# A change to a kernel

A Trainium2 kernel in raw Bass. Each change is traced through the code before it is run; then its result is given, and at the end why.

## The inputs

From the reference program:

~~~python
D_MODEL = 2048
BATCH = 1
SEQ = 256
DEPTH = 2
N_META = 16
N_A = DEPTH // 2
N_B = DEPTH - N_A
HG_KDIM = 128
HG_HEADS = D_MODEL // HG_KDIM
HG_FDIM = HG_HEADS * HG_KDIM
HG_VDIM = D_MODEL // HG_HEADS
CHUNK = 64
FOX_HEADS = 16
FOX_HDIM = D_MODEL // FOX_HEADS
Q_BLOCK = 128
EPS = 1e-6
MASK_VALUE = -1e30
DEPTH_2 = 1
D_MIX = D_MODEL
CONV_CH = D_MIX // 2
HEAD_DIM = 64
N_Q_HEADS = (D_MIX - CONV_CH) // HEAD_DIM
N_KV_HEADS = 2
GQA_GROUP = N_Q_HEADS // N_KV_HEADS
ATTN_CH = N_Q_HEADS * HEAD_DIM
KV_CH = N_KV_HEADS * HEAD_DIM
IN_COLS = 2 * CONV_CH + ATTN_CH + 2 * KV_CH
CONV_K = 31
WINDOW = 128
BLOCK = 128
ROT_DIM = HEAD_DIM // 4
ROPE_THETA = 500000.0
N_KEYS = 128
N_EXPERTS = N_KEYS * N_KEYS
PEER_HEADS = 8
PEER_KEY_DIM = 256
PEER_HALF = PEER_KEY_DIM // 2
PEER_TOPK = 16
PEER_CHUNK = 128
_drawn_inputs = setup_inputs
def setup_inputs(seed=0):
    out = dict(first_inputs(seed))
    for name, value in second_inputs(seed + 1).items():
        if name != "x":
            out[name + "_2"] = value
    return out
def setup_inputs(seed=0):
    import zlib
    import numpy as np
    out = dict(_drawn_inputs(seed))
    spreads = {}
    factors = {'gamma_lb': 3.989,
     'a_out_norm': 2.921,
     'kv_norm': 5.494,
     'fox_b_f': 3.08,
     'fox_k_norm': 7.097,
     'b_norm': 5.394,
     'b_q_norm': 7.122,
     'norm1_g_2': 9.299,
     'conv_ln_g_2': 28.96,
     'conv_ln_b_2': 30.04,
     'q_norm_g_2': 31.841,
     'k_norm_g_2': 32.836,
     'attn_sinks_2': 57.656,
     'norm2_g_2': 21.488,
     'b_in_2': 8.0,
     'conv_dw_b_2': 8.0}
    for name, (base, spread) in spreads.items():
        noise = np.random.default_rng([zlib.crc32(name.encode()), seed]).standard_normal(out[name].shape)
        drawn = base * np.exp(spread * noise) if base else spread * noise
        out[name] = __import__('jax').numpy.asarray(drawn.astype(out[name].dtype))
    for name, factor in factors.items():
        out[name] = (out[name] * factor).astype(out[name].dtype)
    return out
~~~

## The kernel

This version passes the check below. Parts that the changes do not touch are left out, as marked.

~~~python
from contextlib import ExitStack
import numpy as np
import concourse.bass as bass
from concourse import mybir
ALU = mybir.AluOpType
ACT = mybir.ActivationFunctionType
F32 = mybir.dt.float32
F32R = mybir.dt.float32r
BF16 = mybir.dt.bfloat16
U32 = mybir.dt.uint32
I32 = mybir.dt.int32
AX_X = mybir.AxisListType.X
P = 128
D = 2048
KT = D // P
META = 16
SEQ = 256
L = META + SEQ
# ... lines 19 to 21 left out
CH = 64
NCH = SEQ // CH
MID = CH // 2 - 1
CONV_T = 8
# ... lines 26 to 31 left out
T_HGRN = 0
T_AOUT = T_HGRN + 4 * HEADS
T_KV = T_AOUT + KT
T_FORGET = T_KV + 2 * HEADS
T_QZ = T_FORGET + 1
T_BOUT = T_QZ + 2 * HEADS
T_CONV = T_BOUT + KT
T_SWK = T_CONV + 2 * CONV_T
T_SWV = T_SWK + 1
T_SWQ = T_SWV + 1
T_WOUT = T_SWQ + 8
# ... lines 43 to 49 stand in the diff
N_UP = (SEG - EARLY, SEG)
UP_AT = (EARLY, 0)
UP_BEFORE = (0, SEG - EARLY)
T_U = [TILES, TILES + N_UP[0] + SEG]
# ... lines 54 to 59 stand in the diff
                  ("k_norm", HEADS), ("b_norm", KT), ("q_norm", HEADS), ("norm1", KT), ("b_in", 26),
                  ("conv_w", CONV_T * TAPS), ("conv_b", CONV_T), ("ln_g", CONV_T), ("ln_b", CONV_T),
                  ("swq_g", 1), ("swk_g", 1), ("norm2", KT), ("b_f", 1), ("sinks", 16)):
# ... lines 63 to 65 left out
CONSTS = {}
# ... lines 67 to 77 left out
def constants():
    c = np.zeros((P, N_CONSTS), np.float32)
    def put(name, a):
        at, n = CONSTS[name]
# ... lines 82 to 88 left out
    for base in (0, HD):
# ... lines 90 to 122 left out
def static(v):
    return isinstance(v, int)
def need(eng, sem, value):
    if not static(value) or value > 0:
        eng.wait_ge(sem, value)
def within(i, n):
    return not static(i) or 0 <= i < n
class Chain:
    def __init__(self, eng, sem):
        self.eng, self.sem, self.base, self.n = eng, sem, 0, 0
# ... lines 133 to 136 left out
    def run(self, body, full, count, tail):
        for i in range(full + 1):
            before = self.n
            body(i)
        per = self.n - before
        total = self.base + self.n
        with self.eng.Fori(full + 1, count) as i:
            self.base, self.n = total + (i - (full + 1)) * per, 0
            body(i)
            assert self.n == per
        self.base, self.n = total + (count - full - 1) * per, 0
        for i in range(count, count + tail):
            body(i)
class Named:
    pass
class Tile:
    def __init__(self, base, i, s, turn=4):
# ... lines 154 to 163 stand in the diff
        return t
def build(nc, hT_in, params_in, consts_in, masks_in, pos_in, keys_in, w_in, u_in, v_in, out):
    with ExitStack() as ctx:
        def sem(name):
            return ctx.enter_context(nc.semaphore(name))
        def tensor(stack, name, shape, dt=F32, **kw):
            return stack.enter_context(nc.sbuf_tensor(name, shape, dt, **kw))
        params = tensor(ctx, "params", [P, N_PARAMS])
        consts = tensor(ctx, "consts", [P, N_CONSTS])
        rinv = tensor(ctx, "rinv", [P, L])
# ... lines 174 to 188 left out
        hT = tensor(ctx, "hT", [P, KT, L])
        with ExitStack() as st:
# ... lines 191 to 198 stand in the diff
        with ExitStack() as st:
            (g.qr, g.fr, g.vr, g.zr, g.qs, g.fg, g.kk, g.zs, g.sq_q, g.sq_f, g.sq_z, g.logf, g.cum, g.dmid, g.dlast,
             g.e_mid, g.e_nmid, g.e_cum, g.e_last, g.qi, g.ki, g.qe, g.ks, g.osq, g.lnv, g.rn, g.on, g.mm) = (
                tensor(st, "g_" + name, [P, L]) for name in ("qr", "fr", "vr", "zr", "qs", "fg", "kk", "zs", "sq_q",
                                                             "sq_f", "sq_z", "logf", "cum", "dmid", "dlast", "e_mid",
                                                             "e_nmid", "e_cum", "e_last", "qi", "ki", "qe", "ks",
                                                             "osq", "lnv", "rn", "on", "mm"))
# ... lines 206 to 265 left out
        e.gates = tensor(ctx, "e_gates", [P, 3, SEQ, 2], BF16)
        e.iota = tensor(ctx, "e_iota", [P, SUBKEYS], BF16)
        SPREAD_BYTES = STEP * (SUBKEYS + 4 * SEG)
        with ExitStack() as st:
            e.row = tensor(st, "e_row", [P, 2, STEP, SUBKEYS], BF16)
# ... lines 271 to 285 stand in the diff
            r.keys = tensor(st, "r_keys", [P, 2 * PEER_HEADS, P])
            r.qT = tensor(st, "r_qT", [P, SEQ])
# ... lines 288 to 299 left out
        def par(name, j=0, n=1, rows=P):
            at = PARAMS[name][0]
            return params[0:rows, bass.ds(at + j, n)]
        def con(name, rows=P):
            at, n = CONSTS[name]
# ... lines 305 to 315 left out
        def at3(t, j, cols=slice(None)):
            return t[:, bass.ds(j, 1), cols]
        def one3(ap):
            return ap.rearrange("p (a n) -> p a n", a=1)
# ... lines 320 to 322 left out
        w_lo_done = [sem("w_lo_done0"), sem("w_lo_done1")]
        halves_done = sem("halves_done")
        evacuated = sem("evacuated")
        x_hi_done = sem("x_hi_done")
        x_split = sem("x_split")
# ... lines 328 to 337 left out
        cols_all, cols_q = slice(0, L), slice(META, L)
        block = ctx.enter_context(nc.Block())
        def split_hi(act, t):
            act.wait_ge(w_loaded[t.q], 16 * t.m + 16)
            for half in range(2):
                need(act, halves_done, 2 * t.n + half - 3 if not static(t.n) or t.n not in RESUMED else 2 * T_CONV)
                act.activation(whi[:, (2 * t.q + half) % 4, :], raw[:, t.q, half * 1024:(half + 1) * 1024],
                               ACT.Copy).then_inc(w_hi_done, 1)
        def split_lo(eng, t, half):
            eng.wait_ge(w_hi_done, 2 * t.k + half + 1)
            slot, at = (2 * t.q + half) % 4, slice(half * 1024, (half + 1) * 1024)
            eng.tensor_tensor(wlo[:, t.q, at], raw[:, t.q, at], whi[:, slot, :].bitcast(F32),
                              ALU.subtract).then_inc(w_lo_done[half], 1)
        def project(te, t, x, cols, skipped=0, ps=None):
# ... lines 352 to 354 left out
            for half in range(2):
                te.wait_ge(w_lo_done[half], t.k + 1)
                if static(t.n) and t.n in FIRST:
                    te.wait_ge(x_split, SPLITS[t.n] - (8 if half == 0 else 0))
                slot = (2 * t.q + half) % 4
                for k in range(8):
                    kk = half * 8 + k
                    hi, lo = whi[:, slot, k * P:(k + 1) * P], wlo[:, t.q, kk * P:(kk + 1) * P]
                    te.matmul(ps, hi, x[0][:, kk, cols], start=(kk == 0), stop=False)
# ... lines 364 to 370 stand in the diff
            ps = bank[t.q % 2][:, 0:n]
            for kk in range(KT):
                last = te.matmul(ps, raw[:, t.q, kk * P:(kk + 1) * P], x[:, kk, 0:n], start=(kk == 0),
                                 stop=(kk == KT - 1))
                if kk % 8 == 7:
                    last.then_inc(halves_done, 1)
        def landed(eng, t):
            eng.wait_ge(halves_done, 2 * t.n + 2)
        def proj_ps(t, n):
            return bank[t.q % 2][:, 0:n]
        SUM = bank[2]
        def out_steps(base, i, s):
# ... lines 383 to 415 stand in the diff
            def body(i):
                for s in range(4):
                    j, t = out_steps(base, i, s)
                    if splits_next(base, j):
                        split_hi(act, t.next())
                    if within(j - 1, KT):
                        act.wait_ge(evacuated, t.n)
# ... lines 423 to 426 left out
                        else:
                            act.activation(at3(y[0], j - 1, slice(0, n)), at3(hT, j - 1, cols), ACT.Copy,
                                           scale=par(gain, j - 1)).then_inc(x_hi_done, 1)
# ... lines 430 to 441 left out
        def out_vector(ve, ch, spec, halves):
            base, _, cols, gain, y, nroot = spec
            n = cols.stop - cols.start
            def body(i):
                for s in range(4):
                    j, t = out_steps(base, i, s)
                    if within(j - 1, KT):
# ... lines 449 to 455 stand in the diff
                        ve.wait_ge(x_hi_done, SPLITS[base] + j)
                        ve.scalar_tensor_tensor(at3(y[1], j - 1, slice(0, n)), at3(hT, j - 1, cols),
                                                par(gain, j - 1), at3(y[0], j - 1, slice(0, n)).bitcast(F32),
                                                ALU.mult, ALU.subtract).then_inc(x_split, 1)
                    if within(j - 1, KT):
# ... lines 461 to 465 left out
                            ins = ve.tensor_tensor(root[:, 0:n], root[:, 0:n], sq2[:, (s - 1) % 2, 0:n], ALU.add)
# ... lines 467 to 474 stand in the diff
        ROOT_AFTER = {T_AOUT: 2, T_BOUT: 3, T_WOUT: 4}
        def out_pool(po, ch, spec, halves):
            base = spec[0]
            def body(i):
                for s in range(4):
# ... lines 480 to 490 stand in the diff
        fg_done = sem("fg_done")
# ... lines 492 to 519 left out
        def hgrn_tensor(te, ch):
# ... lines 521 to 528 left out
            def body(h):
# ... lines 530 to 544 left out
                if within(p, HEADS):
# ... lines 546 to 551 left out
                    for c_ in range(NCH + 1):
                        cs, rows, _ = span(c_)
# ... lines 554 to 579 left out
                if within(p, HEADS):
                    te.wait_ge(states_done, h)
                    for c_ in range(1, NCH + 1):
                        cs, _, _ = span(c_)
# ... lines 584 to 648 left out
        def hgrn_vector(ve, ch):
# ... lines 650 to 671 left out
            def body(h):
# ... lines 673 to 727 left out
                if within(p, HEADS):
                    ve.wait_ge(ds_done, h)
                    ch.link(ve.tensor_copy(g.state[:, 0, :], B_DS[:, 0:P]))
                    for c_ in range(1, NCH):
                        end = META + CH * c_ - 1
# ... lines 733 to 741 left out
            def body(h):
                for s in range(4):
                    split_lo(po, Tile(T_HGRN, h, s).next(), 1)
# ... lines 745 to 752 left out
            def body(i):
                for u in range(2):
                    h = 2 * i + u
                    if within(h, HEADS):
                        project(te, Tile(T_KV, i, 2 * u), xa, cols_all)
                        project(te, Tile(T_KV, i, 2 * u + 1), xa, cols_all)
                        te.wait_ge(ksq_done, h + 1)
                        need(te, krn_done, h)
                        if static(h) and h == 0:
                            te.wait_ge(root_done, 2)
                        te.matmul(SUM[:, 0:L], con("ones"), f.ksq[:], start=True, stop=True).then_inc(ksum_done, 1)
# ... lines 764 to 839 left out
            def body(i):
                for s in range(4):
                    split_lo(po, Tile(T_KV, i, s).next(), 1)
# ... lines 843 to 1018 left out
            def body(i):
                for s in range(4):
                    t = Tile(T_CONV, i, s)
                    if static(t.n) and t.n == T_CONV:
                        te.wait_ge(xn1_done, KT)
                    project_fp32(te, t, xn1, SEQ)
            ch.run(body, 0, CONV_T // 2, 0)
        def conv_scalar(act, ch):
            def body(i):
                for u in range(2):
                    j = 2 * i + u
                    if within(j - 1, CONV_T):
                        act.wait_ge(evacuated, Tile(T_CONV, i, 2 * u).n)
                        need(act, hconv_done, j - 1)
                        act.activation(c.sg[:], c.gr[:], ACT.Sigmoid, bias=par("b_in", CONV_T + j - 1))\
                            .then_inc(csig_done, 1)
                    if within(j - 1, CONV_T):
                        side_products(act, j)
# ... lines 1037 to 1104 left out
            def body(i):
                for s in range(4):
                    if s % 2 and within(2 * i + s // 2 - 1, CONV_T):
                        side_sum(po, 2 * i + s // 2)
            ch.run(body, 1, CONV_T // 2, 0)
        NQ = 8
        NSLOT = 2 + NQ
        S = Named()
# ... lines 1113 to 1119 left out
        B_RO, B_SA, B_SB, B_TA, B_TB = bank[3], bank[4], bank[5], bank[6], bank[7]
        B_SCS, B_TR = (B_SA, B_SB), (B_TA, B_TB)
        half_p = (slice(0, HD), slice(HD, P))
        def swa_tensor(te, ch):
            for s in range(NSLOT + 6):
# ... lines 1125 to 1165 left out
                if 0 <= j < NQ:
# ... lines 1167 to 1171 left out
                    te.matmul(B_RO[:, 0:SEQ], c.mask[:, MASK_S:MASK_S + P], c.qn[:], start=True, stop=True).then_inc(S.q_rot, 1)
# ... lines 1173 to 1183 left out
                if 0 <= j < NQ:
# ... lines 1185 to 1189 left out
                            last = te.transpose(B_TR[hh][:, n * P:(n + 1) * P], c.pr[hh][:, n * P:(n + 1) * P],
                                                con("ident"))
# ... lines 1192 to 1197 stand in the diff
                    act.activation(c.sg[:], c.gr[:], ACT.Sigmoid, bias=par("b_in", 2 * CONV_T - 1))\
                        .then_inc(csig_done, 1)
                    side_products(act, CONV_T)
                    act.wait_ge(S.table, 1)
                    act.activation(c.sin[:], c.t1[:], ACT.Sin)
                    act.activation(c.cos[:], c.mm[:], ACT.Sin).then_inc(S.table, 1)
                if s == 1:
                    act.wait_ge(evacuated, T_SWK + 1)
                    act.activation(c.k1[:], c.kr[:], ACT.Identity, bias=par("b_in", 24))
                    act.activation(c.ksq[:], c.kr[:], ACT.Square, bias=par("b_in", 24)).then_inc(S.k_bias, 1)
                if s == 2:
                    act.wait_ge(evacuated, T_SWK + 2)
# ... lines 1210 to 1213 left out
                if s == 3:
                    act.wait_ge(S.mean, 1)
                    act.activation(c.mu[:], B_TB[:, 0:SEQ], ACT.Copy, scale=1.0 / (CONV_T * P)).then_inc(S.mu, 1)
# ... lines 1217 to 1224 left out
                if s == 5:
                    act.wait_ge(S.var, CONV_T)
# ... lines 1227 to 1232 stand in the diff
                    need(act, S.o, j)
                    for hh in range(2):
                        last = act.activation(c.pt[hh][:], B_TR[hh][:, 0:3 * P].rearrange("p (a b) -> p a b", a=3),
                                              ACT.Copy)
# ... lines 1237 to 1243 left out
                if 0 <= j < NQ:
                    act.wait_ge(evacuated, T_SWQ + j + 1)
# ... lines 1246 to 1249 left out
                if s - 1 in CONV_SLOTS:
                    act.wait_ge(S.soft, CONV_SLOTS.index(s - 1) + 1)
                    act.activation(c.csig[:], c.gr[:], ACT.Exp, scale=-1.0).then_inc(S.csig, 1)
# ... lines 1253 to 1261 left out
                if s in CONV_SLOTS:
                    k = CONV_SLOTS.index(s)
# ... lines 1264 to 1271 stand in the diff
                    tp = Tile(T_CONV, 0, 2 * CONV_T - 1)
                    landed(ve, tp)
                    ve.wait_ge(csig_done, CONV_T - 1)
                    ve.tensor_tensor(c.gr[:], proj_ps(tp, SEQ), rinv[:, 0:SEQ], ALU.mult).then_inc(evacuated, 1)
# ... lines 1276 to 1286 left out
                    ve.tensor_scalar(c.mm[:], c.t1[:], 0.5, None, ALU.mult).then_inc(S.table, 1)
                    conv_steps(ve, ch, CONV_T // 2, 0, True)
                if s == 1:
                    landed(ve, Tile(T_SWK, 0, 0))
                    ve.tensor_tensor(c.kr[:], proj_ps(Tile(T_SWK, 0, 0), SEQ), rinv[:, 0:SEQ], ALU.mult)\
                        .then_inc(evacuated, 1)
# ... lines 1293 to 1296 left out
                if s == 2:
                    landed(ve, Tile(T_SWV, 0, 0))
                    ve.tensor_tensor(c.vr[:], proj_ps(Tile(T_SWV, 0, 0), SEQ), rinv[:, 0:SEQ], ALU.mult)\
                        .then_inc(evacuated, 1)
# ... lines 1301 to 1305 left out
                if 0 <= j < NQ:
                    tq = Tile(T_SWQ, 0, j)
# ... lines 1308 to 1313 stand in the diff
                    ve.scalar_tensor_tensor(c.gr[:], c.cys[k % 2], -1.0, c.ar[:], ALU.mult, ALU.max)\
                        .then_inc(S.soft, 1)
                if s in CONV_SLOTS:
                    k = CONV_SLOTS.index(s)
# ... lines 1318 to 1321 left out
                    ve.tensor_scalar(c.ct[:], c.cys[k % 2], -40.0, None, ALU.max).then_inc(S.ct, 1)
# ... lines 1323 to 1333 left out
                if s == 3:
# ... lines 1335 to 1337 left out
                    ve.tensor_tensor(c.cv[:], c.cv[:], one3(c.mu[:]).broadcast_to([P, CONV_T, SEQ]),
                                     ALU.subtract).then_inc(S.cen, 1)
# ... lines 1340 to 1346 stand in the diff
                    need(ve, S.tr, j)
                    for hh in range(2):
# ... lines 1349 to 1370 left out
                                                None, ALU.mult)
                    last.then_inc(S.pr, 1)
# ... lines 1373 to 1379 stand in the diff
            ve.tensor_tensor(dst[:], dst[:], c.t1[:], ALU.add).then_inc(done, 1)
        S.q_f_k = sem("s_k_f")
        c.csqs = [c.csq[:], c.acc[:]]
        c.cys = [c.cy[:], c.sg[:]]
# ... lines 1384 to 1389 stand in the diff
        (R.sub, R.top, R.soft) = (
            sem("r_" + name) for name in ("sub", "top", "soft"))
        B_SUB = (bank[3], bank[4])
        R_BANKS = (0, 1, 5, 6)
# ... lines 1394 to 1403 left out
        def route_tensor(te, ch):
            te.wait_ge(rinv_done, 3)
            te.wait_ge(evacuated, T_PEERQ)
            def body(i):
                for s in range(TURN):
                    t, p = route_tile(i, s), s % HEAD
                    project(te, t, xb, slice(0, SEQ), skipped=2, ps=route_ps(t.q))
                    if p - 1 in KEY_AT:
                        w = KEY_AT.index(p - 1)
                        j = 2 * head_of(i, s) + w
                        te.wait_ge(evacuated, t.n)
                        need(te, R.top, j - 1)
                        for n in range(2):
                            last = te.matmul(one3(B_SUB[w][:, n * P:(n + 1) * P]),
                                             r.qT[:, n * P:(n + 1) * P], at3(r.keys, j), start=True, stop=True)
                        last.then_inc(R.sub, 1)
            ch.run(body, 0, 4, 0)
        def keep(act, t, h, p):
            u = 4 * h + UP_KEPT[p]
            act.wait_ge(evacuated, t.n + 1)
            lone(act)
            act.activation(at3(e.coef, u), one3(e.hid[:, UP_KEPT[p] % 2, :]), ACT.Gelu).then_inc(kept, 1)
        def route_scalar(act, ch):
            def body(i):
                for s in range(TURN):
                    split_hi(act, route_tile(i, s).next())
                    if s and (s - 1) % HEAD in UP_KEPT:
                        keep(act, route_tile(i, s - 1), head_of(i, s - 1), (s - 1) % HEAD)
                    if s == 0 and (not static(i) or i):
                        keep(act, route_tile(i - 1, TURN - 1), head_of(i - 1, TURN - 1), HEAD - 1)
# ... lines 1434 to 1440 left out
        def route_vector(ve, ch):
# ... lines 1442 to 1472 left out
            def evacuate(t, h, p):
# ... lines 1474 to 1480 left out
                ve.tensor_tensor(dst, route_ps(t.q), rinv[:, 0:SEQ], ALU.mult).then_inc(evacuated, 1)
# ... lines 1482 to 1486 left out
            def body(i):
                for s in range(TURN):
# ... lines 1489 to 1504 left out
                        sub_top(h, 1)
# ... lines 1506 to 1512 stand in the diff
            positions()
            split_lo(ve, Tile(T_U[0], 0, 1).next(), 0)
            gather(PEER_HEADS - 1, 0)
            split_lo(ve, Tile(T_U[0], 0, 2).next(), 0)
# ... lines 1517 to 1532 left out
        def top8(ve, ch, src, val, idx, tile=None):
# ... lines 1534 to 1551 left out
            def body(i):
                for s in range(TURN):
                    split_lo(po, route_tile(i, s).next(), 1)
# ... lines 1555 to 1557 left out
        spread, spread_in = sem("spread"), sem("spread_in")
        gelu_done, coef_done = sem("gelu_done"), sem("coef_done")
        coef_hi_done, coef_split = sem("coef_hi_done"), sem("coef_split")
        flushed, stored = sem("flushed"), sem("stored")
        STEPS = SEQ // STEP
# ... lines 1563 to 1570 left out
        def slots_scalar(act, ch):
            act.wait_ge(slots_tr, 1)
            for w in range(2):
                act.activation(e.slots[:, w, :, :],
# ... lines 1575 to 1598 stand in the diff
            need(te, spread_in, at - 1)
            if g_ and q < 2:
                te.wait_ge(flushed, 8 * (g_ - 1) + FLUSHED_AT[3 + b] + 1)
# ... lines 1602 to 1605 left out
            last.then_inc(spread, 1)
        def up_project(te, t, ps):
            for half in range(2):
                te.wait_ge(w_lo_done[half], t.k + 1)
                slot = (2 * t.q + half) % 4
                for k in range(8):
                    kk = half * 8 + k
                    hi, lo = whi[:, slot, k * P:(k + 1) * P], wlo[:, t.q, kk * P:(kk + 1) * P]
                    te.matmul(ps, hi, xb[0][:, kk, 0:SEQ], start=(kk == 0), stop=False)
                    te.matmul(ps, hi, xb[1][:, kk, 0:SEQ], start=False, stop=False)
# ... lines 1616 to 1639 stand in the diff
            if g_ == 0:
                act.wait_ge(multiplied, q + 1)
            else:
                act.wait_ge(spread, q + g_ * STEPS + 1)
            act.activation(e.coef[:, first:SEG, q * STEP:(q + 1) * STEP],
                           S_BANKS[q % 2][:].rearrange("p (c e) -> p e c", c=STEP)[:, first:SEG, :], ACT.Copy)\
                .then_inc(spread_in, 1)
        def multiply_kept(ve, q):
            ve.wait_ge(spread, q + 1)
            if q == 0:
                ve.wait_ge(kept, EARLY)
# ... lines 1651 to 1672 stand in the diff
                    if within(j, N_UP[g_]):
                        split_hi(act, t.next())
                    act.wait_ge(evacuated, t.n - g_ * SEG)
                    need(act, coef_done, j - 2 + UP_BEFORE[g_])
                    act.activation(e.act[:, (s + 1) % 2, :], e.hid[:, (s + 1) % 2, :], ACT.Gelu)\
# ... lines 1678 to 1684 stand in the diff
            b, at = q % 2, q + g_ * STEPS
            now = slice(q * STEP, (q + 1) * STEP)
            if g_ == 0 and q >= 2:
                multiply_kept(ve, q - 2)
            else:
                need(ve, spread, at - 1)
            ve.tensor_tensor(pairs(e.one[:, b, :, :]), keys(g_ * SEG, SEG), per_token(e.slots[:, 1, now, :], SEG),
                             ALU.is_equal).then_inc(one_set, 1)
            ve.tensor_tensor(pairs(e.row[:, b, :, :]), keys(0, SUBKEYS), per_token(e.slots[:, 0, now, :], SUBKEYS),
                             ALU.is_equal)
            ve.wait_ge(one_set, at + 1)
            for w in range(3):
                last = ve.tensor_tensor(pairs(e.col[:, b, w, :, :]), pairs(e.one[:, b, :, :]),
                                        per_token(e.gates[:, w, now, :], SEG), ALU.mult)
            last.then_inc(cols_set, 1)
# ... lines 1700 to 1705 left out
        def gate_parts(ve, ch):
# ... lines 1707 to 1712 left out
            ch.link(ve.tensor_tensor(e.rest[:, 1, :], e.rest[:, 0, :], e.gates[:, 1, :, 0], ALU.subtract))
            ch.link(ve.tensor_copy(e.gates[:, 2, :, :], twice(e.rest[:, 1, :])))
        def both_lo(ve, t):
# ... lines 1716 to 1764 stand in the diff
                    ve.wait_ge(gelu_done, j + UP_BEFORE[g_])
                    k = UP_AT[g_] + j - 1
                    ve.tensor_tensor(at3(e.coef, k), one3(e.act[:, (s + 1) % 2, :]), at3(e.coef, k),
# ... lines 1768 to 1774 stand in the diff
            return not static(i) or t.n < TILES_ALL
        def down_tensor(te, ch, g_):
            te.wait_ge(evacuated, T_V[g_] - g_ * SEG)
# ... lines 1778 to 1780 left out
            def body(i):
                for s in range(4):
                    j, t = 4 * i + s, Tile(T_V[g_], i, s)
                    te.wait_ge(coef_split, j + 1 + g_ * SEG)
                    final = static(j) and j == SEG - 1
                    for half in range(2):
                        te.wait_ge(w_lo_done[half], t.k + 1)
# ... lines 1788 to 1796 left out
                        last.then_inc(halves_done, 1)
            ch.run(body, 0, SEG // 4 - 1, 1)
        def down_scalar(act, ch, g_):
            def coef_hi(j, b):
                act.activation(one3(e.coef_hi[:, b, :]), at3(e.coef, j), ACT.Copy).then_inc(coef_hi_done, 1)
            act.wait_ge(coef_done, UP_BEFORE[g_] + N_UP[g_])
            coef_hi(0, 0)
            def body(i):
                for s in range(4):
                    j, t = 4 * i + s, Tile(T_V[g_], i, s)
                    if within_all(t.next(), i):
                        split_hi(act, t.next())
                    if within(j + 1, SEG):
                        act.wait_ge(halves_done, 2 * t.n)
                        lone(act)
                        coef_hi(j + 1, (s + 1) % 2)
            ch.run(body, 0, SEG // 4 - 1, 1)
        def down_vector(ve, ch, g_):
            def coef_lo(j, b):
# ... lines 1816 to 1819 left out
            def body(i):
                for s in range(4):
                    j, t = 4 * i + s, Tile(T_V[g_], i, s)
                    if within_all(t.next(), i):
                        both_lo(ve, t.next())
                    if within(j + 1, SEG):
                        coef_lo(j + 1, (s + 1) % 2)
# ... lines 1827 to 1835 left out
        def _(sp):
# ... lines 1837 to 1874 left out
        def _(te):
# ... lines 1876 to 1891 left out
        def _(act):
# ... lines 1893 to 1904 left out
            act.wait_ge(S.m, NQ)
            act.wait_ge(S.cm, CONV_T)
# ... lines 1907 to 1913 left out
        def _(ve):
# ... lines 1915 to 1921 left out
            out_vector(ve, ch, OUT[1], (0,))
# ... lines 1923 to 1929 stand in the diff
                down_vector(ve, ch, g_)
            flush(ve, SEGS - 1)
        @block.gpsimd
        def _(po):
            ch = Chain(po, pool_chain)
            hgrn_pool(po, ch)
            out_pool(po, ch, OUT[0], (1,))
            kv_pool(po, ch)
            qz_pool(po, ch)
# ... lines 1939 to 1945 stand in the diff
def kernel(**inputs):
# ... lines 1947 to 1977 left out
    def put(name, v):
        at, n = PARAMS[name]
# ... lines 1980 to 2014 left out
~~~

## The check

Each version is built for the chip and then run in the instruction-level simulator with its race detector on. The run must end, and the outputs must be finite and agree with the reference within bounds. A version can fail by a data race, a semaphore race, a deadlock, NaN or inf, wrong values, a read of memory that it has not written, or a refusal by the build. The simulator fills memory that was never written with NaN and refuses most reads of bytes that still belong to an earlier tile.

## Change 1, to the kernel above

~~~diff
--- before.py
+++ after.py
@@ -43,7 +43,7 @@
 T_PEERQ = T_WOUT + KT
 EARLY = 32
 TILES = T_PEERQ + 2 * PEER_HEADS + EARLY
-NATIVE = T_PEERQ - T_CONV
+NATIVE = T_WOUT - T_CONV
 SUBKEYS = 128
 SEGS = 2
 SEG = SUBKEYS // SEGS
@@ -54,6 +54,7 @@
 T_V = [T_U[g] + N_UP[g] for g in range(SEGS)]
 TILES_ALL = T_V[1] + SEG
 STEP = 8
+N_ACT = 18
 PARAMS = {}
 _at = 0
 for _name, _n in (("a_norm", KT), ("gamma0", KT), ("gamma1", KT), ("a_out_norm", HEADS), ("kv_norm", KT),
@@ -154,10 +155,10 @@
         self.q = (base + s) % 4
         self.m = i * (turn // 4) + (base + s) // 4
         self.n = 4 * self.m + self.q
-        self.k = self.n - (NATIVE if base >= T_PEERQ else 0)
+        self.k = self.n - (NATIVE if base >= T_WOUT else 0)
     def next(self):
         t = Tile.__new__(Tile)
-        t.k = T_CONV if static(self.n) and self.n == T_PEERQ - 1 else self.k + 1
+        t.k = T_CONV if static(self.n) and self.n == T_WOUT - 1 else self.k + 1
         t.q = (self.q + 1) % 4
         t.m = self.m + (self.q == 3)
         t.n = self.n + 1
@@ -191,8 +192,6 @@
             xn1 = tensor(st, "xn1", [P, KT, SEQ])
         xb = (tensor(ctx, "xb_hi", [P, KT, L], F32R), tensor(ctx, "xb_lo", [P, KT, L], F32R))
         innermost = ExitStack()
-        with ExitStack() as st:
-            xn2 = tensor(st, "xn2", [P, KT, SEQ])
         xa = (tensor(innermost, "xa_hi", [P, KT, L], F32R), tensor(innermost, "xa_lo", [P, KT, L], F32R))
         bank = [ctx.enter_context(nc.psum_tensor(f"bank{i}", [P, 512], F32)) for i in range(8)]
         g = Named()
@@ -271,15 +270,15 @@
             e.one = tensor(st, "e_one", [P, 2, STEP, SEG], BF16)
             e.col = tensor(st, "e_col", [P, 2, 3, STEP, SEG], BF16)
             with ExitStack() as s2:
-                e.act = tensor(s2, "e_act", [P, 2, SEQ])
+                e.coef_lo = tensor(s2, "e_coef_lo", [P, 2, SEQ], F32R)
             with ExitStack() as s2:
-                e.coef_lo = tensor(s2, "e_coef_lo", [P, 2, SEQ], F32R)
+                e.act = tensor(s2, "e_act", [P, N_ACT, SEQ])
         with ExitStack() as st:
-            st.enter_context(nc.sbuf_tensor("e_skip", [P, SPREAD_BYTES + 2 * SEQ], F32))
+            st.enter_context(nc.sbuf_tensor("e_skip", [P, SPREAD_BYTES + N_ACT * SEQ], F32))
             e.coef = tensor(st, "e_coef", [P, SEG, SEQ])
         r = Named()
         with ExitStack() as st:
-            st.enter_context(nc.sbuf_tensor("r_skip", [P, SPREAD_BYTES + 2 * SEQ + EARLY * SEQ], F32))
+            st.enter_context(nc.sbuf_tensor("r_skip", [P, SPREAD_BYTES + N_ACT * SEQ + EARLY * SEQ], F32))
             e.e1 = tensor(st, "e_e1", [P, GROUPS, SLOTS])
             e.e2 = tensor(st, "e_e2", [P, GROUPS, SLOTS])
             e.gate = tensor(st, "e_gate", [P, GROUPS, SLOTS])
@@ -364,7 +363,7 @@
                     te.matmul(ps, hi, x[1][:, kk, cols], start=False, stop=False)
                     last = te.matmul(ps, lo, x[0][:, kk, cols], start=False, stop=(kk == KT - 1))
                 last.then_inc(halves_done, 1)
-        RESUMED = (T_PEERQ, T_PEERQ + 1)
+        RESUMED = (T_WOUT, T_WOUT + 1)
         def project_fp32(te, t, x, n):
             te.wait_ge(evacuated, t.n - 1)
             te.wait_ge(w_loaded[t.q], 16 * t.m + 16)
@@ -383,33 +382,25 @@
             j = 4 * i + s
             return j, Tile(base, i, s)
         OUT = ((T_AOUT, xb, cols_all, "kv_norm", xa, 1), (T_BOUT, xa, cols_q, "norm1", xn1, 3),
-               (T_WOUT, xn2, cols_q, "norm2", xb, 4))
-        SPLITS = {T_HGRN: 16, T_AOUT: 32, T_KV: 48, T_QZ: 64, T_BOUT: 80, T_WOUT: 80, T_PEERQ: 96}
+               (T_WOUT, xa, cols_q, "norm2", xb, 4))
+        SPLITS = {T_HGRN: 16, T_AOUT: 32, T_KV: 48, T_QZ: 64, T_BOUT: 80, T_WOUT: 96, T_PEERQ: 112}
         FIRST = (T_AOUT, T_KV, T_QZ, T_BOUT, T_PEERQ)
         SQ_BEFORE = {T_AOUT: 4, T_BOUT: 4 + 16, T_WOUT: 4 + 32}
         def out_tensor(te, ch, spec):
             base, x, cols, _, _, _ = spec
             n = cols.stop - cols.start
-            if base == T_WOUT:
-                te.wait_ge(S.cm, CONV_T)
-                te.wait_ge(S.m, NQ)
+            if base not in FIRST:
+                te.wait_ge(x_split, SPLITS[base])
             def body(i):
                 for s in range(4):
-                    if base == T_WOUT:
-                        project_fp32(te, Tile(base, i, s), x, n)
-                    else:
-                        project(te, Tile(base, i, s), x, slice(0, n))
+                    project(te, Tile(base, i, s), x, slice(0, n))
             ch.run(body, 0, KT // 4, 0)
             te.wait_ge(sq_added, ADDED_BEFORE[base] + KT)
             te.wait_ge(root_done, {T_AOUT: 1, T_BOUT: 2, T_WOUT: 3}[base])
             te.matmul(SUM[:, 0:n], con("ones"), root[:, 0:n], start=True, stop=True).then_inc(sum_done, 1)
         xn1_done = sem("xn1_done")
         def splits_next(base, j):
-            if base == T_AOUT:
-                return within(j, KT)
-            if base == T_BOUT:
-                return within(j, KT - 1)
-            return static(j) and j == KT - 1
+            return within(j, KT - 1 if base == T_BOUT else KT)
         def out_scalar(act, ch, spec):
             base, _, cols, gain, y, _ = spec
             n = cols.stop - cols.start
@@ -449,7 +440,7 @@
                         ve.wait_ge(halves_done, 2 * t.n)
                         ve.tensor_tensor(at3(hT, j - 1, cols), one3(bank[(t.q + 3) % 4 % 2][:, 0:n]),
                                          at3(hT, j - 1, cols), ALU.add).then_inc(evacuated, 1)
-                    if base != T_WOUT and splits_next(base, j):
+                    if splits_next(base, j):
                         for half in halves:
                             split_lo(ve, t.next(), half)
                     if within(j - 1, KT) and base != T_BOUT:
@@ -467,8 +458,7 @@
                         ins.then_inc(sq_added, 1)
                     if static(j) and j == KT:
                         break
-            if base != T_WOUT:
-                ve.wait_ge(w_lo_done[0], base + 1)
+            ve.wait_ge(w_lo_done[0], base + 1 if base < T_WOUT else T_CONV + 1)
             ch.run(body, 1, 3, 2)
             ve.wait_ge(root_done, ROOT_AFTER[base])
             ve.reciprocal(rinv[:, 0:n], root[:, 0:n]).then_inc(rinv_done, 1)
@@ -480,11 +470,7 @@
                     if splits_next(base, 4 * i + s):
                         for half in halves:
                             split_lo(po, Tile(base, i, s).next(), half)
-            if base == T_WOUT:
-                po.wait_ge(w_lo_done[0], T_CONV)
-                body(KT // 4 - 1)
-            else:
-                ch.run(body, 0, 3, 1)
+            ch.run(body, 0, 3, 1)
         zeros_l = zt[:]
         masks_f, masks_c, masks_r = sem("masks_f"), sem("masks_c"), sem("masks_r")
         gates_done = sem("gates_done")
@@ -1192,6 +1178,8 @@
                     last.then_inc(S.tr, 1)
         def swa_scalar(act, ch):
             for s in range(NSLOT + 6):
+                if s == NSLOT - 1:
+                    split_hi(act, Tile(T_SWK, 0, s).next())
                 if s == 0:
                     act.wait_ge(evacuated, T_SWK)
                     act.wait_ge(hconv_done, CONV_T - 1)
@@ -1227,6 +1215,10 @@
                     ch.link(act.activation(c.lnv[:], B_TA[:, 0:SEQ], ACT.Ln, bias=con("eps"),
                                            scale=1.0 / (CONV_T * P)))
                     act.activation(c.rstd[:], c.lnv[:], ACT.Exp, scale=-0.5).then_inc(S.rstd, 1)
+                if s - 2 in CONV_SLOTS:
+                    k = CONV_SLOTS.index(s - 2)
+                    act.wait_ge(S.cm, k + 1)
+                    act.activation(xa[0][:, k, 0:SEQ], c.cm[:], ACT.Copy).then_inc(x_hi_done, 1)
                 j = s - 7
                 if 0 <= j < NQ:
                     act.wait_ge(S.tr, j + 1)
@@ -1264,8 +1256,18 @@
                     act.wait_ge(S.ct, k + 1)
                     ch.link(act.activation(c.kr[:], c.ct[:], ACT.Exp, scale=-1.0))
                     act.activation(c.ar[:], c.kr[:], ACT.Ln, bias=con("one")).then_inc(S.cy, 1)
+                j = s - 8
+                if 0 <= j < NQ:
+                    act.wait_ge(S.m, j + 1)
+                    act.activation(xa[0][:, CONV_T + j, 0:SEQ], c.mm[:], ACT.Copy).then_inc(x_hi_done, 1)
         CONV_SLOTS = [6 + k for k in range(CONV_T)]
         def swa_vector(ve, ch):
+            xcount = [0]
+            def lo_part(tile_k, src):
+                xcount[0] += 1
+                ve.wait_ge(x_hi_done, SPLITS[T_BOUT] + xcount[0])
+                ve.tensor_tensor(xa[1][:, tile_k, 0:SEQ], src, xa[0][:, tile_k, 0:SEQ].bitcast(F32),
+                                 ALU.subtract).then_inc(x_split, 1)
             for s in range(NSLOT + 6):
                 t = Tile(T_SWK, 0, s)
                 if s == 0:
@@ -1308,6 +1310,8 @@
                     landed(ve, tq)
                     need(ve, S.q_bias, j)
                     ve.tensor_tensor(c.qr[:], proj_ps(tq, SEQ), rinv[:, 0:SEQ], ALU.mult).then_inc(evacuated, 1)
+                if s - 2 in CONV_SLOTS:
+                    lo_part(CONV_SLOTS.index(s - 2), c.cm[:])
                 if s - 1 in CONV_SLOTS:
                     k = CONV_SLOTS.index(s - 1)
                     ve.wait_ge(S.cy, k + 1)
@@ -1340,7 +1344,8 @@
                 j = s - 8
                 if 0 <= j < NQ:
                     ve.wait_ge(S.o, j + 1)
-                    ve.tensor_copy(xn2[:, CONV_T + j, :], B_RO[:, SEQ:2 * SEQ]).then_inc(S.m, 1)
+                    ve.wait_ge(x_split, SPLITS[T_BOUT] + xcount[0])
+                    ve.tensor_copy(c.mm[:], B_RO[:, SEQ:2 * SEQ]).then_inc(S.m, 1)
                 j = s - 6
                 if 0 <= j < NQ:
                     ve.wait_ge(S.sc, j + 1)
@@ -1373,7 +1378,11 @@
                 if s - 1 in CONV_SLOTS:
                     k = CONV_SLOTS.index(s - 1)
                     ve.wait_ge(S.csig, k + 1)
-                    ve.tensor_tensor(xn2[:, k, :], c.cys[k % 2], c.csig[:], ALU.mult).then_inc(S.cm, 1)
+                    need(ve, x_split, SPLITS[T_BOUT] + xcount[0])
+                    ve.tensor_tensor(c.cm[:], c.cys[k % 2], c.csig[:], ALU.mult).then_inc(S.cm, 1)
+                j = s - 8
+                if 0 <= j < NQ:
+                    lo_part(CONV_T + j, c.mm[:])
         def rotary(ve, ch, src, dst, done):
             ve.tensor_tensor(dst[:], src[:], c.cos[:], ALU.mult)
             ch.link(ve.tensor_tensor(c.t1[:], B_RO[:, 0:SEQ], c.sin[:], ALU.mult))
@@ -1384,6 +1393,9 @@
         S.soft, S.csig = sem("s_soft"), sem("s_csig")
         def swa_pool(po, ch):
             for s in range(NSLOT):
+                if s == NSLOT - 1:
+                    for half in range(2):
+                        split_lo(po, Tile(T_SWK, 0, s).next(), half)
                 if s == 0:
                     side_sum(po, CONV_T)
         R = Named()
@@ -1506,7 +1518,7 @@
                     if p == 5:
                         candidates()
             ve.tensor_copy(e.iota[:], con("iota"))
-            ve.wait_ge(w_lo_done[0], T_CONV + 1)
+            ve.wait_ge(w_lo_done[0], T_PEERQ + 1 - NATIVE)
             ch.run(body, 1, 4, 0)
             split_lo(ve, Tile(T_U[0], 0, 0).next(), 0)
             evacuate(Tile(T_U[0] - 1, 0, 0), PEER_HEADS - 1, HEAD - 1)
@@ -1575,24 +1587,41 @@
                                bank[3][:, w * SEQ:(w + 1) * SEQ].rearrange("p (a b) -> p a b", b=1)
                                .broadcast_to([P, SEQ, 2]), ACT.Copy)
             act.activation(e.slot_gate, bank[4][:, 0:SEQ], ACT.Copy).then_inc(slots_in, 1)
-        AHEAD = 12
         S_BANKS = (bank[3], bank[4])
-        UP_BANKS = (2, 7, 5, 6, 0, 1)
-        FLUSHED_AT = {b: n for n, b in enumerate((2, 3, 4, 7, 5, 6, 0, 1))}
-        def up_bank(j):
-            return UP_BANKS[j // 2] if j < AHEAD else UP_BANKS[j % 4]
-        def up_ps(j):
-            half = j % 2 if j < AHEAD else 0
-            return bank[up_bank(j)][:, half * SEQ:(half + 1) * SEQ]
+        U_BANKS = R_BANKS
+        FIRST_UP = T_U[1] % 4
+        FLUSHED_AT = {b: n for n, b in enumerate((U_BANKS[FIRST_UP], 3, U_BANKS[(FIRST_UP + 1) % 4], 4,
+                                                  U_BANKS[(FIRST_UP + 2) % 4], U_BANKS[(FIRST_UP + 3) % 4], 2, 7))}
+        STATIC_UP = 32
+        def up_ps(q):
+            return bank[U_BANKS[q % 4]][:, 0:SEQ]
         UP_FIRST = (3, 0)
-        STEPS_A_TILE = 4
         def steps_of(g_, j):
             k = j - UP_FIRST[g_]
-            return range(k * STEPS_A_TILE, (k + 1) * STEPS_A_TILE) if 0 <= k < STEPS // STEPS_A_TILE else ()
-        def late_of(g_, j):
-            start = UP_FIRST[g_] + STEPS // STEPS_A_TILE
-            done = lambda i: 0 if i < start else min(4 * (i - start + 1), i)
-            return range(done(j - 1), done(j))
+            upto = lambda k: min((8 * k + 4) // 5, STEPS)
+            return range(upto(k), upto(k + 1)) if k >= 0 else ()
+        def up_plan(g_):
+            last = max(j for j in range(STATIC_UP) if steps_of(g_, j))
+            end = STATIC_UP if N_UP[g_] == STATIC_UP else STATIC_UP - 1
+            plan, hid, act, gated = [], 0, 0, 0
+            for j in range(end + 1):
+                gates = range(gated, min(gated + 5, act) if last < j < end else act if j == end else gated)
+                gated = gates.stop
+                hids, acts = [], []
+                while act < hid and (act < N_ACT or act - N_ACT < gated):
+                    acts.append(act)
+                    act += 1
+                while j >= UP_FIRST[g_] and hid < j and (hid < N_ACT + 2 or hid - N_ACT - 2 < gated) and hid - 2 < act:
+                    hids.append(hid)
+                    hid += 1
+                    while act < hid and (act < N_ACT or act - N_ACT < gated):
+                        acts.append(act)
+                        act += 1
+                rest = range(gated, j if j == end else gated)
+                gated = rest.stop
+                plan.append((gates, hids, acts, rest))
+            assert hid == act == gated == end
+            return plan
         def spread_step(te, g_, q):
             b, at = q % 2, q + g_ * STEPS
             te.wait_ge(cols_set, at + 1)
@@ -1616,24 +1645,23 @@
                     last = te.matmul(ps, lo, xb[0][:, kk, 0:SEQ], start=False, stop=(kk == KT - 1))
                 last.then_inc(halves_done, 1)
         def up_tensor(te, ch, g_):
-            for j in range(16):
+            for j in range(STATIC_UP):
                 if j == UP_FIRST[0] and g_ == 0:
                     slots_tensor(te, ch)
                 t = Tile(T_U[g_], j // 4, j % 4)
-                if j >= AHEAD:
-                    te.wait_ge(evacuated, T_U[g_] - g_ * SEG + 2 * (j - AHEAD + 1))
-                elif g_:
-                    te.wait_ge(flushed, 8 * (g_ - 1) + FLUSHED_AT[up_bank(j)] + 1)
-                elif up_bank(j) in R_BANKS:
-                    te.wait_ge(evacuated, T_U[0])
-                up_project(te, t, up_ps(j))
+                if g_ and j < 4:
+                    te.wait_ge(flushed, 8 * (g_ - 1) + FLUSHED_AT[U_BANKS[t.q]] + 1)
+                else:
+                    te.wait_ge(evacuated, t.n - g_ * SEG - 3)
+                up_project(te, t, up_ps(t.q))
                 for q in steps_of(g_, j):
                     spread_step(te, g_, q)
-            with te.Fori(4, N_UP[g_] // 4) as i:
-                for s in range(4):
-                    t = Tile(T_U[g_], i, s)
-                    te.wait_ge(evacuated, t.n - g_ * SEG - 3)
-                    up_project(te, t, up_ps(AHEAD + s))
+            if N_UP[g_] > STATIC_UP:
+                with te.Fori(STATIC_UP // 4, N_UP[g_] // 4) as i:
+                    for s in range(4):
+                        t = Tile(T_U[g_], i, s)
+                        te.wait_ge(evacuated, t.n - g_ * SEG - 3)
+                        up_project(te, t, up_ps(t.q))
         multiplied = sem("multiplied")
         def spread_in_of(act, g_, q):
             first = EARLY if g_ == 0 else 0
@@ -1651,22 +1679,24 @@
             now = e.coef[:, 0:EARLY, q * STEP:(q + 1) * STEP]
             ve.tensor_tensor(now, S_BANKS[q % 2][:].rearrange("p (c e) -> p e c", c=STEP)[:, 0:EARLY, :], now,
                              ALU.mult).then_inc(multiplied, 1)
-        def gelu(act, g_, j, b):
+        def gelu(act, g_, j):
             act.wait_ge(evacuated, T_U[g_] - g_ * SEG + j + 1)
-            need(act, coef_done, j - 1 + UP_BEFORE[g_])
-            act.activation(e.act[:, b, :], e.hid[:, b, :], ACT.Gelu).then_inc(gelu_done, 1)
+            need(act, coef_done, (j - N_ACT + 1 if j >= N_ACT else 0) + UP_BEFORE[g_])
+            act.activation(e.act[:, j % N_ACT, :], e.hid[:, j % 2, :], ACT.Gelu).then_inc(gelu_done, 1)
         def up_scalar(act, ch, g_):
-            for j in range(16):
+            for j, (_, _, acts, _) in enumerate(up_plan(g_)):
                 if j == UP_FIRST[0] and g_ == 0:
                     slots_scalar(act, ch)
-                if g_ or j >= UP_FIRST[0]:
+                if j < STATIC_UP and (g_ or j >= UP_FIRST[0]):
                     split_hi(act, Tile(T_U[g_], j // 4, j % 4).next())
                 if j == 0 and g_:
                     act.wait_ge(coef_split, SEG * g_)
+                for k in acts:
+                    gelu(act, g_, k)
                 for q in steps_of(g_, j):
                     spread_in_of(act, g_, q)
-                for k in late_of(g_, j):
-                    gelu(act, g_, k, k % 2)
+            if N_UP[g_] == STATIC_UP:
+                return
             def body(i):
                 for s in range(4):
                     j, t = 4 * i + s, Tile(T_U[g_], i, s)
@@ -1678,7 +1708,7 @@
                         .then_inc(gelu_done, 1)
                     if static(j) and j == N_UP[g_]:
                         break
-            with act.Fori(4, N_UP[g_] // 4) as i:
+            with act.Fori(STATIC_UP // 4, N_UP[g_] // 4) as i:
                 body(i)
             body(N_UP[g_] // 4)
         def operands(ve, g_, q):
@@ -1716,49 +1746,54 @@
             for half in range(2):
                 split_lo(ve, t, half)
         def hidden(ve, g_, j):
-            ve.wait_ge(halves_done, 2 * (T_U[g_] + (j | 1 if j < AHEAD else j) + 1))
+            t = Tile(T_U[g_], j // 4, j % 4)
+            landed(ve, t)
             need(ve, gelu_done, j - 1 + UP_BEFORE[g_])
-            ve.tensor_tensor(e.hid[:, j % 2, :], up_ps(j), rinv[:, 0:SEQ],
-                             ALU.mult).then_inc(evacuated, 1)
+            ve.tensor_tensor(e.hid[:, j % 2, :], up_ps(t.q), rinv[:, 0:SEQ], ALU.mult).then_inc(evacuated, 1)
         def gated(ve, g_, j):
             ve.wait_ge(gelu_done, j + 1 + UP_BEFORE[g_])
             k = UP_AT[g_] + j
-            ve.tensor_tensor(at3(e.coef, k), one3(e.act[:, j % 2, :]), at3(e.coef, k), ALU.mult)\
+            ve.tensor_tensor(at3(e.coef, k), one3(e.act[:, j % N_ACT, :]), at3(e.coef, k), ALU.mult)\
                 .then_inc(coef_done, 1)
         def up_vector(ve, ch, g_):
             if g_ == 0:
                 gate_parts(ve, ch)
                 ve.wait_ge(w_lo_done[1], T_U[0] + UP_FIRST[0] + 1 - NATIVE)
             else:
-                for q in steps_of(g_, 0)[:2]:
+                for q in steps_of(g_, 0):
                     operands(ve, g_, q)
                 flush(ve, g_ - 1)
-            for j in range(16):
-                steps, late = steps_of(g_, j), late_of(g_, j)
-                for q in steps[:2]:
-                    if q >= 2 or g_ == 0:
+            last = max(j for j in range(STATIC_UP) if steps_of(g_, j))
+            for j, (gates, hids, _, rest) in enumerate(up_plan(g_)):
+                steps = steps_of(g_, j)
+                if j or g_ == 0:
+                    for q in steps[:1]:
                         operands(ve, g_, q)
-                if g_ == 0 and late and late[0] == 0:
-                    multiply_kept(ve, STEPS - 2)
-                    multiply_kept(ve, STEPS - 1)
-                if g_ or j >= UP_FIRST[0]:
+                if j == last + 1:
+                    if g_ == 0:
+                        multiply_kept(ve, STEPS - 2)
+                        multiply_kept(ve, STEPS - 1)
+                if j < STATIC_UP and (g_ or j >= UP_FIRST[0]):
                     both_lo(ve, Tile(T_U[g_], j // 4, j % 4).next())
-                for q in steps[2:]:
-                    operands(ve, g_, q)
-                for n, k in enumerate(late):
-                    if n == 0:
-                        ve.wait_ge(spread_in, STEPS * (g_ + 1))
+                if j == last + 1:
+                    ve.wait_ge(spread_in, STEPS * (g_ + 1))
+                for k in gates:
+                    gated(ve, g_, k)
+                for k in hids:
                     hidden(ve, g_, k)
-                    if n:
-                        gated(ve, g_, k - 1)
-                if late:
-                    gated(ve, g_, late[-1])
+                if j or g_ == 0:
+                    for q in steps[1:]:
+                        operands(ve, g_, q)
+                for k in rest:
+                    gated(ve, g_, k)
+            if N_UP[g_] == STATIC_UP:
+                return
             def body(i):
                 for s in range(4):
                     j, t = 4 * i + s, Tile(T_U[g_], i, s)
                     ve.wait_ge(halves_done, 2 * t.n)
                     need(ve, gelu_done, j - 2 + UP_BEFORE[g_])
-                    ve.tensor_tensor(e.hid[:, (s + 1) % 2, :], up_ps(AHEAD + (s + 3) % 4), rinv[:, 0:SEQ],
+                    ve.tensor_tensor(e.hid[:, (s + 1) % 2, :], up_ps(t.q + 3), rinv[:, 0:SEQ],
                                      ALU.mult).then_inc(evacuated, 1)
                     if within(j, N_UP[g_]):
                         both_lo(ve, t.next())
@@ -1768,7 +1803,7 @@
                                      ALU.mult).then_inc(coef_done, 1)
                     if static(j) and j == N_UP[g_]:
                         break
-            with ve.Fori(4, N_UP[g_] // 4) as i:
+            with ve.Fori(STATIC_UP // 4, N_UP[g_] // 4) as i:
                 body(i)
             body(N_UP[g_] // 4)
         def within_all(t, i):
@@ -1923,7 +1958,7 @@
             conv_vector(ve, ch)
             ve.wait_ge(masks_c, 32)
             swa_vector(ve, ch)
-            out_vector(ve, ch, OUT[2], ())
+            out_vector(ve, ch, OUT[2], (0,))
             route_vector(ve, ch)
             for g_ in range(SEGS):
                 up_vector(ve, ch, g_)
@@ -1939,7 +1974,7 @@
             out_pool(po, ch, OUT[1], (1,))
             conv_pool(po, ch)
             swa_pool(po, ch)
-            out_pool(po, ch, OUT[2], (0, 1))
+            out_pool(po, ch, OUT[2], (1,))
             route_pool(po, ch)
             for j in range(UP_FIRST[0]):
                 split_lo(po, Tile(T_U[0], j // 4, j % 4).next(), 1)
~~~

### Trace

1. The diff in order.
 - `NATIVE`, `Tile.k`, `next`, `RESUMED`: the hi/lo split of weights resumes at T_WOUT instead of T_PEERQ.
 - `N_ACT = 18`: `e.act` grows from 2 to 18 slots; `e_skip` and `r_skip` shift with it.
 - `xn2` goes; OUT[2] reads `xa`. `SPLITS`, `out_tensor`, `splits_next`, `out_vector` and `out_pool` follow (`x_split`, `w_lo_done`).
 - swa: scalar writes `xa[0]` from `c.cm` and `c.mm`, vector writes `xa[1]`, and the weight split of tile T_WOUT is added on scalar and pool.
 - up phase: banks by `t.q`, new `steps_of`, `up_plan`, 32 static tiles, and new orders in `up_scalar` and `up_vector` (`multiplied`, `spread_in`, `w_hi_done`, `gelu_done`, `coef_done`).

2. Tile numbers: T_CONV=161, T_SWK=177, T_WOUT=187, T_PEERQ=203, T_U[0]=251, T_V[0]=283, T_U[1]=347. NATIVE becomes 26. Tile 187 has k=161, and `next()` of 186 also gives 161. `split_hi` of 187 waits `halves_done` 322, so every earlier split tile is consumed. It raises `w_hi_done` to 323 and 324, and pool waits for exactly those. Tile 189 is not in RESUMED and needs 375, which is tile 187's first half, the owner of the slot. This closes.

3. Does `w_lo_done[0]` mix vector's and pool's increments? Pool's at slot 9 follows `w_hi_done` 323, hence `halves_done` 322, hence every earlier vector increment. Vector resumes only after `ve.wait_ge(w_lo_done[0], ... T_CONV + 1)` = 162. In route the wait is 203+1-26=178, the count reached with tile 203's half 0, split by vector. Closed.

4. `xa` in swa. Scalar's order at s=8 is cm 0 then m 0, and vector's `lo_part` order is the same, so `x_hi_done` 81 and 82 pair correctly. The s=9 rewrite of `c.mm` follows `x_split` 80+3. The rewrite of `c.cm` at the end of s=8 follows 81, whose `lo_part` waited for scalar's copy. Sixteen parts give 96, which `out_tensor` awaits; OUT[2] then takes 97..112, matching SPLITS[T_PEERQ]. The allocation of `c.cm` is in lines left out, so nothing is concluded from it.

5. Space: `e.act` grows by 16*1024 = 16384 bytes. The shapes of `raw` and `wlo`, and whether they share bytes, are left out, so no total can be formed.

6. Up banks: tile 251 has q=3 and uses bank 6. It waits for `evacuated` 248, so tile 247 on the same bank is drained. In segment 1, tiles 347..350 use banks 6, 0, 1, 5, with flush positions 0, 2, 4, 5. Closed as far as the printed lines go.

7. `up_plan(0)`: end is 32 and the last spread is at j=22. Hids reach 20 by j=20. At j=23 gates 0..4 open slots, then hids 20..22. At j=32 hid 31, act 31 and rest 31 close the assertion. TE tile 23 needs 20 evacuations, which are present; tile 24 needs the 21st, made at j=23 without tile 24's result. Closed.

8. `steps_of` for g_=0 starts at j=3 with `upto(k) = min((8*k+4)//5, 32)`: upto(0)=0, upto(1)=2, upto(2)=4, upto(3)=5. So j=3 carries steps 0 and 1, j=4 carries 2 and 3, and j=5 carries 4.

9. Can scalar finish j=3? Its order is `split_hi` of tile 4, then gelus 0, 1, 2, then `spread_in_of(0)` and `spread_in_of(1)`. For g_==0 these wait `act.wait_ge(multiplied, q + 1)`, so finishing j=3 needs `multiplied` at 2.

10. Who raises `multiplied`? Only `multiply_kept`. It is called from `operands` as `if g_ == 0 and q >= 2: multiply_kept(ve, q - 2)`, and for 30 and 31 at j = last+1 = 23. The second increment is therefore `multiply_kept(1)`, called inside `operands(ve, 0, 3)`.

11. Vector by hand. At j=3: `operands(0)`, `both_lo` of tile 4, hids 0..2, then `operands(1)` with no multiply. At j=4: `for q in steps[:1]` gives `operands(2)`, so `multiply_kept(0)` and `multiplied`=1. Next is `both_lo(ve, Tile(T_U[0], 1, 0).next())`, tile 5. `operands(3)` stands in `for q in steps[1:]`, after `both_lo` and the hids.

12. `both_lo` of tile 5 calls `split_lo`, which waits `w_hi_done` at 2*t.k+1. Scalar raises it in `split_hi` of tile 5, the first action of its j=4. Through j=3 it has only made the hi parts up to tile 4, a count of exactly 2*k for tile 5, one short.

13. Could anything else break the circle? Pool handles only half 1 of the first three next tiles and raises neither semaphore. In the printed lines of the up phase TE raises `spread` and `halves_done` only. Scalar, at j=3, holds on `multiplied` 2; vector, at j=4, holds on `w_hi_done` for tile 5; each engine runs its own stream in order. The cycle is scalar j=3 → vector `operands(3)` → vector `both_lo` tile 5 → scalar j=4 → scalar j=3.

14. Does the old order show the same circle? It had steps 0..3 at j=3, with steps 2 and 3 after `both_lo` of tile 4, giving `multiplied` 2. At j=4 it ran `operands(4)` and `operands(5)`, both before `both_lo`, giving 4. Scalar j=3 needed exactly 4. The new `steps[:1]` leaves the second multiply behind `both_lo`, so the circle is new.

15. Segment 1 is free of this wait, because `spread_in_of` there waits on `spread` only. The fault lies in segment 0, on its second spread tile, on every schedule.

16. Weighing: the renumbering, the `xa` handoff and the bank rotation hold in the printed lines. The certain fault is the scalar/vector cycle at j=3/j=4 of the first up phase. No earlier fault was established, so the run is expected to stop there with engines waiting for ever.

Verdict before the run: it deadlocks (chance of passing: 6 in 100).

### Result

The version deadlocked.

~~~text
DeadlockException: Deadlock detected!
simulate(): machine quiescent with 8 timeline(s) still parked — deadlock:
  Core 0: ACT waits for DVE, DVE waits for ACT.
  The program has branches, so an instruction said to be still to come may never run.
  Core 0: ACT is stuck at I-14719 (Activation, kernel.py:1672): multiplied (Sem228) is 1 and must be >= 2. DVE I-19098 (TensorTensor, kernel.py:1680) would add 1, but comes 4 instructions after I-19091, where DVE is stuck; 30 more instructions would add to it.
  Core 0: DVE is stuck at I-19091 (TensorTensor, kernel.py:348): w_hi_done (Sem105) is 460 and must be >= 461. ACT I-14722 (Activation, kernel.py:343) would add 1, but comes 2 instructions after I-14719, where ACT is stuck; 173 more instructions would add to it.
  Core 0: PL is stuck at I-21217 (EventSemaphore, just after kernel.py:348): barrier_Pool_Activation_PE_DVE_SP_gather (Sem96) is 0 and must be >= 4. SP I-21214 (Drain, just after kernel.py:1907) would add 1, but comes 85 instructions after I-21228, where SP is stuck; 3 more instructions would add to it.
  Core 0: SP is stuck at I-21228 (FusedRegOps, just before kernel.py:1887): halves_done (Sem108) is 512 and must be >= 514. PE I-6450 (Matmult, kernel.py:1645) would add 1, but comes 49 instructions after I-6400, where PE is stuck; 173 more instructions would add to it.
  ... the rest is left out
~~~

## Trying a fix

Steps 11 to 13 found it: `multiplied` 1 under 2 (ACT), `w_hi_done` 460 under 461 (DVE, tile 256, k=230). One-step tile j=5 would repeat it, `multiply_kept(3)` standing in `operands(5)` at j=6; so all multiplies of j-1 must precede `both_lo` at j.

~~~diff
--- before.py
+++ after.py
@@ -1715,8 +1715,5 @@
             b, at = q % 2, q + g_ * STEPS
             now = slice(q * STEP, (q + 1) * STEP)
-            if g_ == 0 and q >= 2:
-                multiply_kept(ve, q - 2)
-            else:
-                need(ve, spread, at - 1)
+            need(ve, spread, at - 1)
             ve.tensor_tensor(pairs(e.one[:, b, :, :]), keys(g_ * SEG, SEG), per_token(e.slots[:, 1, now, :], SEG),
                              ALU.is_equal).then_inc(one_set, 1)
@@ -1767,11 +1764,10 @@
             for j, (gates, hids, _, rest) in enumerate(up_plan(g_)):
                 steps = steps_of(g_, j)
+                if g_ == 0:
+                    for q in steps_of(g_, j - 1):
+                        multiply_kept(ve, q)
                 if j or g_ == 0:
                     for q in steps[:1]:
                         operands(ve, g_, q)
-                if j == last + 1:
-                    if g_ == 0:
-                        multiply_kept(ve, STEPS - 2)
-                        multiply_kept(ve, STEPS - 1)
                 if j < STATIC_UP and (g_ or j >= UP_FIRST[0]):
                     both_lo(ve, Tile(T_U[g_], j // 4, j % 4).next())
~~~

At each j the vector engine first multiplies the steps of j-1. Their `spread` needs only operands of j-1 and copies of earlier tiles, so scalar finishes j-1 before `both_lo` needs it. The 32 multiplies keep their order; step 31 falls at j=23, ahead of the `spread_in` wait. `operands` keeps the same `spread` count. No space is added. The remaining risk is a race or wrong value later, in code the deadlock never let run. Chance of passing: 80 in 100.

The patched version passed the check.

The run confirms that the cycle is gone and that the rest of the program ends with right values; the patched version was not run on a chip. The patch cures the fault, and the change's step spread, banks and static tiles stay. It orders more than the operands need: `operands(2)`, for one, now follows the wait for `spread` 2, where 1 was enough. The two hunks ran together, so neither is proven alone. One sentence before the run says too much with "needs only": `spread_step` also stands behind `up_project` of its own tile in TensorE's stream. That tile's weights are split before turn j-1 of the vector engine, and the `evacuated` count it waits for is reached by the end of that turn, so no new cycle follows.

## Why change 1 failed

The rule comes from the code and the message: in each engine's in-order stream, an increment behind a wait cannot arrive before that wait is met, so two engines that each wait for an increment behind the other's wait stop for ever. Before the change, ScalarE's j=3 needed four multiplies: two ran in `steps[2:]` at j=3 and the last two in `steps[:2]` at j=4, all before `both_lo` of tile 5. The Trainium skill's architecture page gives each engine its own instruction stream, with semaphores as the only sync, so a chip would hang too (not run).

The trace in hindsight. The forecast was right, with the reported cause. Steps 8 to 12 decided it, and step 14 correctly found the old order safe. Step 13's "TE raises `spread` and `halves_done` only" covers the printed lines and not the left-out body of `slots_tensor`; the message names only ScalarE and VectorE as the sources of the two missing increments. Steps 4 and 5 rightly left the home of `c.cm` and the space total open; the patched version passes with both unchanged, so they raise no fault in the check. No second fault was named, and none showed.

To carry over. When a change alters how many steps fall in each loop turn, or where they stand in it, recount for every turn which increments the other engine needs to finish turn j, and check that each is issued before the first wait on that engine's turn j+1.
